# A change to a kernel

A Trainium2 kernel in Tile for eight cores. Each change is traced through the code before it is run; then its result is given, and at the end why.

## The inputs

From the reference program:

~~~python
D_MODEL = 1024
BATCH = 1
SEQ = 1024
DEPTH = 2
GRID_W = 64
CTX_LEN = 256
N_MIXERS = 4
EPS = 1e-6
POOL_WINDOWS = (2, 4, 8, 16)
POOL_GROUPS = 4
POOL_GW = D_MODEL // POOL_GROUPS
LRU_WIDTH = D_MODEL
LRU_BLOCKS = 8
LRU_BW = LRU_WIDTH // LRU_BLOCKS
CONV_W = 4
LRU_C = 8.0
HEAD_DIM = 64
N_Q_HEADS = D_MODEL // HEAD_DIM
N_KV_HEADS = 4
Q_BLOCK = 128
ROPE_THETA = 10000.0
GMLP_HALF = 3 * D_MODEL
GMLP_GROUPS = 4
GMLP_GW = GMLP_HALF // GMLP_GROUPS
GMLP_CHUNK = 128
N_EXPERTS = 16
EXPERT_FF = D_MODEL
CAPACITY_FACTOR = 2
kernel_name = 'hybrid_interleaved_diffusion_block'
~~~

The reference program's inputs, by name, type and shape, before any split over the cores:

~~~text
x: bfloat16 [1, 1024, 1024]
c: bfloat16 [1, 1024]
ctx: bfloat16 [1, 256, 1024]
c_ctx: bfloat16 [1024]
mod_w: bfloat16 [2, 1024, 6144]
mod_b: bfloat16 [2, 6144]
pool_w: bfloat16 [1, 4, 256, 256]
pool_scale: bfloat16 [1, 1024]
lru_w_in: bfloat16 [1, 1024, 2048]
lru_conv_w: bfloat16 [1, 4, 1024]
lru_conv_b: bfloat16 [1, 1024]
lru_wa: bfloat16 [1, 2, 8, 128, 128]
lru_ba: bfloat16 [1, 2, 1024]
lru_wx: bfloat16 [1, 2, 8, 128, 128]
lru_bx: bfloat16 [1, 2, 1024]
lru_lam: bfloat16 [1, 2, 1024]
lru_w_out: bfloat16 [1, 1024, 1024]
attn_w_qkv: bfloat16 [0, 1024, 1536]
attn_q_gain: bfloat16 [0, 64]
attn_k_gain: bfloat16 [0, 64]
attn_w_o: bfloat16 [0, 1024, 1024]
gmlp_w_in: bfloat16 [0, 1024, 6144]
gmlp_ln_g: bfloat16 [0, 3072]
gmlp_ln_b: bfloat16 [0, 3072]
gmlp_w_s: bfloat16 [0, 4, 128, 128]
gmlp_b_s: bfloat16 [0, 4, 128]
gmlp_w_out: bfloat16 [0, 3072, 1024]
moe_router: bfloat16 [2, 1024, 16]
moe_w_gate: bfloat16 [2, 16, 1024, 1024]
moe_w_up: bfloat16 [2, 16, 1024, 1024]
moe_w_down: bfloat16 [2, 16, 1024, 1024]
final_gain: bfloat16 [1024]
~~~

## The kernel

This version passes the check below. Parts that the changes do not touch are left out, as marked.

~~~python
from concourse import bass, mybir
from concourse.masks import make_identity
BF = mybir.dt.bfloat16
F32 = mybir.dt.float32
F16 = mybir.dt.float16
I32 = mybir.dt.int32
ACT = mybir.ActivationFunctionType
ALU = mybir.AluOpType
AX = mybir.AxisListType
A8 = ("core_a", "core_b", "hbm")
A4 = ("core_a", "core_b")
GROUPS = [list(range(8))]
EPS = 1e-6
PACE = 3
def input_shard_spec():
    return {
        "x": (None, None, A4),
        "ctx": (None, None, A4),
        "mod_w": (None, None, A8),
        "mod_b": (None, A8),
        "pool_w": (None, A4, None, "hbm"),
        "pool_scale": (None, A8),
# ... lines 23 to 34 left out
def kernel(tc, ins, outs):
    nc = tc.nc
    V, S, P, PE, SY = nc.vector, nc.scalar, nc.gpsimd, nc.tensor, nc.sync
# ... lines 38 to 40 left out
    dep_sync = mybir.DependencyInfo(mybir.DependencyClass.Sync, mybir.DependencyReason.DATA)
    def allgather(dst, src, pattern="R p f -> S p R f", rearrange=False, stream=None):
        with tc.collective(replica_groups=GROUPS, shared_outs=[dst], sems=1, stream=stream) as cc:
            (r,) = cc.sems
            kw = {"rearrange": pattern} if rearrange else {"repeat": pattern}
            inc = cc.remote_dma_broadcast_einops(dst, src, remote_sem=r, **kw)
            cc.wait_inc(r, inc, acquire=[dst])
    dep_order = mybir.DependencyInfo(mybir.DependencyClass.NoSync, mybir.DependencyReason.DATA)
    phase_ops, phase_load = [], []
    def table(name):
        ld = S.preload_act_table_set(name)
        for o in phase_ops:
            tc.add_manual_dep(ld.ins, o.ins.name, dep_order, reason="table phase")
        phase_ops.clear()
        phase_load[:] = [ld]
    def act(*a, **k):
        o = S.activation(*a, **k)
        if phase_load:
            tc.add_manual_dep(o.ins, phase_load[0].ins.name, dep_order, reason="table phase")
        phase_ops.append(o)
        return o
    LNEXP, EXPS, SILU = "natural_log_exp_and_others", "exp_and_others", "silu_and_others"
    from contextlib import ExitStack
    with ExitStack() as st:
        cst = st.enter_context(tc.sbuf_pool(name="cst", bufs=1))
        wp = st.enter_context(tc.sbuf_pool(name="wp", bufs=1))
        per = st.enter_context(tc.sbuf_pool(name="per", bufs=1))
        psp = st.enter_context(tc.psum_pool(name="psp", bufs=7))
        scopes = []
        iok = cst.tile([128, 1024], F16, name="iok")
        P.iota(iok[:], [[1, 1024]], base=0, channel_multiplier=0, allow_small_or_imprecise_dtypes=True)
        wps = st.enter_context(tc.psum_pool(name="wps", bufs=1))
        wtile = wps.tile([128, 512], F32, name="wtile")
        def warm(n, after):
            for q in range(n):
                o = PE.matmul(wtile[:], lhsT=iok[:, 0:128], rhs=iok[:, 0:512], start=True, stop=True)
                tc.add_manual_dep(o.ins, after.ins.name, dep_order if q else dep_sync, reason="warm clock")
                after = o
        def push(name):
            p = tc.sbuf_pool(name=name, bufs=1, reuse_waits="tile")
            scopes.append(p)
            return p.__enter__()
        def pop():
            scopes.pop().__exit__(None, None, None)
        pA = push("pA")
        def ps(dt=F32):
            t = psp.tile([128, 512 if dt == F32 else 1024], dt, name="ps", tag="ps")
            return t
        table(LNEXP)
        rowc = cst.tile([16, 128], BF, name="rowc")
# ... lines 91 to 93 left out
        def load_mod(l, dma):
            mw[l] = wp.tile([128, 8, 768], BF, name=f"mw{l}", tag="w", bufs=5)
            for k in range(0, 8, 2):
                dma(mw[l][:, k:k + 2, :], ins["mod_w"][l].rearrange("(k p) n -> p k n", p=128)[:, k:k + 2, :])
        load_mod(0, lambda o, i: SY.dma_start(out=o, in_=i))
        mb = cst.tile([1, 2, 768], BF, name="mb")
        SY.dma_start(out=mb[0:1, :, :], in_=ins["mod_b"][:, :].unsqueeze(0))
        half = pid_s % 2
        rows = cst.tile([16, 128], BF, name="rows")
        V.memset(rows[:], 0.0)
        xo = pA.tile([128, 10, 128], BF, name="xo")
        SY.dma_start(out=xo[:, 0:8, :], in_=ins["x"][0, :, bass.ds(half * 128, 128)].rearrange("(i p) c -> p i c", p=128))
        SY.dma_start(out=xo[:, 8:10, :], in_=ins["ctx"][0, :, bass.ds(half * 128, 128)].rearrange("(i p) c -> p i c", p=128))
        xg = pA.tile([128, 10, 256], BF, name="xg", tag="t20a")
        SY.dma_start(out=xg[:, 0:8, :], in_=ins["x"][0].rearrange("(i p) c -> p i c", p=128))
        SY.dma_start(out=xg[:, 8:10, :], in_=ins["ctx"][0].rearrange("(i p) c -> p i c", p=128))
        pw = cst.tile([128, 2, 128], BF, name="pw")
        SY.dma_start(out=pw[:], in_=ins["pool_w"][0, 0].rearrange("(h p) d -> p h d", p=128))
        rtb = cst.tile([128, 2, 8, 16], BF, name="rtb")
# ... lines 113 to 116 left out
        def paced(dst, src):
            d = SY.dma_start(out=dst, in_=src)
            if gate:
                tc.add_manual_dep(d.ins, gate[-1].ins.name, dep_sync, reason="hold weight loads")
            if len(chain) >= PACE:
                tc.add_manual_dep(d.ins, chain[-PACE].ins.name, dep_sync, reason="pace weight loads")
            chain.append(d)
        W = {}
        def load_expert(l, e, names=("moe_w_gate", "moe_w_up", "moe_w_down")):
            for nm in names:
                last = e == 1 and nm == "moe_w_down"
                t = wp.tile([128, 8, 1024], BF, name=f"{nm}{l}{e}", tag="g" if last else "w", bufs=1 if last else 5)
                src = ins[nm][l, e].rearrange("(k p) n -> p k n", p=128)
                for k in range(0, 8, 2):
                    paced(t[:, k:k + 2, :], src[:, k:k + 2, :])
                W[l, e, nm] = t
        rt = cst.tile([128, 2, 16], F32, name="rt")
        V.tensor_copy(rt[:], rtb[:, :, bass.ds(pid_v, 1), :].rearrange("p l o e -> p l (o e)"))
        idF = cst.tile([128, 128], F32, name="idF")
        make_identity(nc, idF[:])
        idB = cst.tile([128, 128], BF, name="idB")
# ... lines 138 to 140 left out
        colc = cst.tile([128, 16], F32, name="colc")
        V.tensor_copy(colc[:], pt[:, 0:16])
        sil = cst.tile([128, 8, 4], BF, name="sil")
        sf = cst.tile([128, 2, 8], F32, name="sf")
        sfv = sf[:].rearrange("p s k -> p (s k)")
        act(sfv, colc[:], ACT.Exp, scale=-1.0)
        V.tensor_scalar(sfv, sfv, 1.0, None, op0=ALU.add)
# ... lines 148 to 151 left out
        idH = cst.tile([128, 128], F16, name="idH")
        V.tensor_copy(idH[:], idF[:])
        Dt = pA.tile([128, 128], F32, name="Dt")
        P.iota(Dt[:], [[-1, 128]], base=0, channel_multiplier=1, allow_small_or_imprecise_dtypes=True)
        ip = cst.tile([128, 1], F32, name="ip")
        P.iota(ip[:], [[0, 1]], base=0, channel_multiplier=1, allow_small_or_imprecise_dtypes=True)
        P.dma_start(out=rows[11:12, :], in_=ins["pool_scale"][:, :])
        P.dma_start(out=rows[0:4, :], in_=ins["lru_conv_w"][0])
        P.dma_start(out=rows[4:5, :], in_=ins["lru_conv_b"][:, :])
        P.dma_start(out=rows[5:7, :], in_=ins["lru_ba"][0])
        P.dma_start(out=rows[7:9, :], in_=ins["lru_bx"][0])
        P.dma_start(out=rows[9:11, :], in_=ins["lru_lam"][0])
        P.dma_start(out=rows[12:13, :], in_=ins["final_gain"][:].unsqueeze(0))
        trl = pA.tile([128, 128], F32, name="trl")
        V.tensor_scalar(trl[:], Dt[:], 0.0, None, op0=ALU.is_lt)
        onesB = cst.tile([128, 128], BF, name="onesB")
        V.memset(onesB[:], 1.0)
        halfB = cst.tile([128, 1], BF, name="halfB")
        V.memset(halfB[:], 0.5)
        onesF = cst.tile([8, 128], F32, name="onesF")
        V.memset(onesF[:], 1.0 / 1024.0)
        ones128 = cst.tile([128, 128], F32, name="ones128")
        P.memset(ones128[:], 1.0)
        one7 = cst.tile([128, 1], F32, name="one7")
        V.memset(one7[:], 1.0 + 2.0 ** -23)
        kct = cst.tile([128, 8], I32, name="kct")
        for i in range(8):
            V.memset(kct[:, i:i + 1], ((7 - i) << 2) | 2)
        kc = cst.tile([128, 2], I32, name="kc")
        V.tensor_copy(kc[:, 0:1], kct[:, bass.ds(pid_v, 1)])
        V.tensor_copy(kc[:, 1:2], kct[:, bass.ds(pid_v // 4, 1)])
        tmask = cst.tile([128, 128], I32, name="tmask")
        V.tensor_scalar(tmask[:], trl[:], -2.0, -1.0, op0=ALU.mult, op1=ALU.add)
        sel = {}
        for T in (10, 8):
            q = 2 * T
            sel[T] = cst.tile([3 * q, q], BF, name=f"sel{T}")
            V.tensor_tensor(sel[T][:], idB[0:3 * q, 0:q], idB[0:3 * q, q:2 * q], op=ALU.add)
            V.tensor_tensor(sel[T][:], sel[T][:], idB[0:3 * q, 2 * q:3 * q], op=ALU.add)
        epsc = cst.tile([128, 1], F32, name="epsc")
        V.memset(epsc[:], EPS)
        bsel = cst.tile([1, 4], BF, name="bsel")
        V.memset(bsel[:], 0.0)
        V.memset(bsel[0:1, 0:2], 1.0)
        ext = cst.tile([128, 10, 2, 4], F16, name="ext")
# ... lines 197 to 201 left out
        wtab = cst.tile([128, 4], F32, name="wtab")
        for g in range(4):
            V.memset(wtab[:, g:g + 1], float(2 ** g))
        wh = cst.tile([128, 1], F32, name="wh")
        V.tensor_copy(wh[:], wtab[:, bass.ds(pid_v // 2, 1)])
        nwh = cst.tile([128, 1], F32, name="nwh")
        V.tensor_scalar(nwh[:], wh[:], -1.0, None, op0=ALU.mult)
        w2 = cst.tile([128, 1], F32, name="w2")
        V.tensor_scalar(w2[:], wh[:], 2.0, None, op0=ALU.mult)
        band = {}
        for dj in (-1, 0, 1):
            sh = pA.tile([128, 128], F32, name=f"bsh{dj}", tag="bsh")
            V.tensor_scalar(sh[:], Dt[:], float(128 * dj), None, op0=ALU.add)
            g0 = pA.tile([128, 128], F32, name=f"bg{dj}", tag="bg")
            V.tensor_scalar(g0[:], sh[:], nwh[:, 0:1], None, op0=ALU.is_ge)
            bb = pA.tile([128, 128], BF, name=f"band{dj}")
            if dj == 0:
                bf = pA.tile([128, 128], F32, name="bandf")
                V.scalar_tensor_tensor(bf[:], sh[:], wh[:, 0:1], g0[:], op0=ALU.is_lt, op1=ALU.mult)
                nw2 = pA.tile([128, 1], F32, name="nw2")
# ... lines 222 to 226 left out
        cnt = pA.tile([128, 3], F32, name="cnt")
        V.tensor_scalar(cnt[:, 0:1], ip[:], wh[:, 0:1], wh[:, 0:1], op0=ALU.min, op1=ALU.add)
        V.tensor_copy(cnt[:, 1:2], w2[:])
        rp = pA.tile([128, 1], F32, name="rp")
        V.tensor_scalar(rp[:], ip[:], -1.0, 128.0, op0=ALU.mult, op1=ALU.add)
        V.tensor_scalar(cnt[:, 2:3], rp[:], wh[:, 0:1], wh[:, 0:1], op0=ALU.min, op1=ALU.add)
        invc = pA.tile([128, 3], F32, name="invc")
        V.reciprocal(invc[:], cnt[:])
        dcnt = pA.tile([128, 3], F32, name="dcnt")
        V.tensor_scalar(dcnt[:], cnt[:], -1.0, w2[:, 0:1], op0=ALU.mult, op1=ALU.add)
        dfirst = pA.tile([128, 128], BF, name="dfirst")
        V.tensor_scalar(dfirst[:], idF[:], dcnt[:, 0:1], None, op0=ALU.mult)
        dlast = pA.tile([128, 128], BF, name="dlast")
        V.tensor_scalar(dlast[:], idF[:], dcnt[:, 2:3], None, op0=ALU.mult)
        cols = cst.tile([128, 16], F32, name="cols")
        rbias = [cst.tile([128, 2, 16], F32, name=f"rbias{l}") for l in range(2)]
        def router_bias(l, after, wk):
            n = 2 - l
            tmp = wk.tile([128, 2, 8, 16], F32, name=f"rbt{l}", tag="rbt")
            for q in range(n):
                P.tensor_tensor(tmp[:, q], rtb[:, l], modall[l][:, 24:32, q:q + 1].to_broadcast([128, 8, 16]), op=ALU.mult)
            for m in (4, 2, 1):
                P.tensor_tensor(tmp[:, 0:n, 0:m], tmp[:, 0:n, 0:m], tmp[:, 0:n, m:2 * m], op=ALU.add)
            pb_ = ps()
            for q in range(n):
                o = PE.matmul(pb_[:, 16 * q:16 * q + 16], lhsT=ones128[:], rhs=tmp[:, q, 0, :], start=True, stop=True, skip_group_check=True)
                tc.add_manual_dep(o.ins, after.ins.name, dep_order, reason="behind the critical products")
            V.tensor_copy(rbias[l][:, 0:n, :], pb_[:, 0:16 * n].rearrange("p (s e) -> p s e", e=16))
        rws = {}
        def router_weight(l):
            if l not in rws:
                sc2 = cst.tile([128, 2], F32, name=f"sc2{l}")
                V.tensor_scalar(sc2[:], own[l][:, 4, :], 1.0, None, op0=ALU.add)
                rws[l] = cst.tile([128, 2, 16], F32, name=f"rw{l}")
                for q in range(2 - l):
                    V.tensor_scalar(rws[l][:, q, :], rt[:, l, :], sc2[:, q:q + 1], None, op0=ALU.mult)
            return rws[l]
        def channel_columns():
            pt2 = ps(BF)
            PE.transpose(pt2[:, 0:16], rows[:], idB[0:16, 0:16])
            V.tensor_copy(cols[:], pt2[:, 0:16])
# ... lines 268 to 272 left out
        modall = [None, None]
        own = [None, None]
        g2 = [None, None]
        def modulation(l, after=None):
            pm = ps()
            for k in range(8):
                for b in range(6):
                    o = PE.matmul(pm[:, 4 * b:4 * b + 4], lhsT=mw[l][:, k, 128 * b:128 * b + 128], rhs=sil[:, k, :],
                              start=(k == 0 and b == 0), stop=False, skip_group_check=True)
                    if after is not None:
                        tc.add_manual_dep(o.ins, after.ins.name, dep_order, reason="behind the critical products")
# ... lines 284 to 286 left out
            ms = cst.tile([128, 6, 4], F32, name=f"ms{l}", tag="ms")
            V.tensor_copy(ms[:], pm[:, 0:24].rearrange("p (b s) -> p b s", s=4))
            msum = cst.tile([128, 12], F32, name=f"msum{l}", tag="msum")
            V.tensor_tensor(msum[:].rearrange("p (b s) -> p b s", s=2), ms[:, :, 0:2], ms[:, :, 2:4], op=ALU.add)
            ma = cst.tile([128, 8, 12], F32, name=f"modall{l}")
            allgather(ma[:], msum[:], stream="m")
            modall[l] = ma.rearrange("p r (b s) -> p (r b) s", s=2)
            ow = cst.tile([128, 6, 2], F32, name=f"own{l}")
            ow16 = cst.tile([128, 2], F32, name=f"own16{l}")
# ... lines 296 to 302 left out
        xT = pA.tile([128, 2, 1280], BF, name="xT")
# ... lines 304 to 313 left out
        ss0 = pA.tile([128, 10], F32, name="ss0")
        sqd = pA.tile([128, 128], F32, name="sqd")
        for i in range(10):
            S.activation(sqd[:], xo[:, i, :], ACT.Square, scale=1.0 / 32.0, accum_out=ss0[:, i:i + 1])
        ss0g = pA.tile([128, 8, 10], F32, name="ss0g")
        allgather(ss0g[:], ss0[:])
        rs0 = pA.tile([128, 10], F32, name="rs0")
        V.tensor_reduce(rs0[:], ss0g[:].rearrange("p r i -> p i r"), axis=AX.X, op=ALU.add)
        def rstd(t, src=None):
            act(t, t if src is None else src, ACT.Ln, bias=epsc[:, 0:1])
            act(t, t, ACT.Exp, scale=-0.5)
        channel_columns()
        rstd(rs0[:])
        gcol = pA.tile([128, 2], F32, name="gcol")
# ... lines 328 to 333 left out
        gbc = pA.tile([128, 2, 128], F32, name="gbc")
        S.copy(gbc[:], pg[:, 0:256].rearrange("p (s d) -> p s d", s=2))
        sc1g = pA.tile([128, 2, 2], F32, name="sc1g")
        V.tensor_scalar(sc1g[:], modall[0][:, bass.ds((pid_v // 2) * 2 + 8, 2), :], 1.0, None, op0=ALU.add)
        whi = pA.tile([128, 2, 2, 128], BF, name="whi")
        wlo = pA.tile([128, 2, 2, 128], BF, name="wlo")
        wf = pA.tile([128, 2, 2, 128], F32, name="wf")
# ... lines 341 to 345 left out
        uf = pA.tile([128, 10, 128], F32, name="uf", tag="t5a")
        uhi = pA.tile([128, 10, 128], BF, name="uhi")
        ulo = pA.tile([128, 10, 128], BF, name="ulo")
# ... lines 349 to 363 left out
        x1 = per.tile([128, 10, 128], F32, name="x1", tag="xtm")
# ... lines 365 to 390 left out
        def transpose_f32(dst3, src_of, n):
            for b in range(0, n, 4):
                m = min(4, n - b)
                pt_ = ps()
                for i in range(b, b + m):
                    PE.transpose(pt_[:, 128 * (i - b):128 * (i - b) + 128], src_of(i), idF[:])
                V.tensor_copy(dst3[:, b:b + m, :], pt_[:, 0:128 * m].rearrange("p (i d) -> p i d", d=128))
        def moe_front(l, T, xtm, xTf, wk, xs, xs_pool, more):
            nb = 2 if T == 10 else 1
            hs = wk.tile([128, T, 128], F16, name=f"hs{l}", tag="hs")
            hg = wp.tile([128, 8, T, 128], F16, name=f"hg{l}", tag="g")
            L = wk.tile([128, nb, 17], F32, name=f"L{l}", tag="L")
            if l == 0:
                rw = router_weight(l)
                M = wk.tile([128, 8, nb, 17], F32, name=f"M{l}", tag="M")
                sqc = wk.tile([128, 2], F32, name=f"sqc{l}", tag="sqc")
                pl = ps()
                for i in range(T):
                    lgm = PE.matmul(pl[:, 16 * i:16 * i + 16], lhsT=xTf[:, 128 * i:128 * i + 128], rhs=rw[:, 1 if i >= 8 else 0, :], start=True, stop=True)
                sq = wk.tile([128, 128], F32, name=f"sq{l}", tag="sq")
                for i in range(T):
                    S.activation(sq[:], xtm[:, i, :], ACT.Square, scale=1.0 / 32.0, accum_out=M[:, i, 0, 16:17] if i < 8 else sqc[:, i - 8:i - 7])
                V.tensor_copy(M[:, :, 0, 0:16], pl[:, 0:128].rearrange("p (i e) -> p i e", e=16))
                if nb == 2:
                    for h in range(2):
                        V.tensor_copy(M[:, 4 * h:4 * h + 4, 1, 0:16], pl[:, 128 + 16 * h:144 + 16 * h].unsqueeze(1).to_broadcast([128, 4, 16]))
                        V.tensor_copy(M[:, 4 * h:4 * h + 4, 1, 16], sqc[:, h:h + 1].to_broadcast([128, 4]))
                mg = wk.tile([128, 8, nb * 17], F32, name=f"mg{l}", tag="mg")
                allgather(mg[:], M[:].rearrange("p i s e -> p i (s e)"), "R p S f -> S p R f", rearrange=True)
                if l == 0:
                    router_bias(0, lgm, wk)
                V.tensor_reduce(L[:].rearrange("p i e -> p (i e)"), mg[:].rearrange("p r f -> p f r"), axis=AX.X, op=ALU.add)
            else:
                rwf = wk.tile([128, 8, 16], F32, name="rwf")
                sc2f = wk.tile([128, 8], F32, name="sc2f")
                V.tensor_scalar(sc2f[:], modall[1][:, 32:40, 0], 1.0, None, op0=ALU.add)
                V.tensor_tensor(rwf[:], rtb[:, 1], sc2f[:].unsqueeze(2).to_broadcast([128, 8, 16]), op=ALU.mult)
                x3oT = wk.tile([128, 8, 128], F32, name="x3oT")
                transpose_f32(x3oT[:], lambda i: xtm[:, i, :], 8)
                pl = ps()
                for k in range(8):
                    PE.matmul(pl[:, 0:16], lhsT=x3oT[:, k, :], rhs=rwf[:, k, :], start=(k == 0), stop=(k == 7))
                V.tensor_tensor(L[:, 0, 16:17], ss3[:, 0:1], ss3[:, 1:2], op=ALU.add)
                V.tensor_copy(L[:, 0, 0:16], pl[:, 0:16])
            Gs = wk.tile([128, nb, 17], F32, name=f"Gs{l}", tag="Gs")
            rstd(Gs[:, :, 16], L[:, :, 16])
            lg = wk.tile([128, nb, 16], F32, name=f"lg{l}", tag="lg")
            for s in range(nb):
                V.scalar_tensor_tensor(lg[:, s, :], L[:, s, 0:16], Gs[:, s, 16:17], rbias[l][:, s, :], op0=ALU.mult, op1=ALU.add)
            mx = wk.tile([128, nb], F32, name=f"mx{l}", tag="mx")
            V.tensor_reduce(mx[:], lg[:], axis=AX.X, op=ALU.max)
            V.tensor_tensor(lg[:], lg[:], mx[:].unsqueeze(2).to_broadcast([128, nb, 16]), op=ALU.subtract)
            ex = wk.tile([128, nb, 16], F32, name=f"ex{l}", tag="ex")
            sm = wk.tile([128, nb], F32, name=f"sm{l}", tag="sm")
            for s in range(nb):
                act(ex[:, s, :], lg[:, s, :], ACT.Exp, accum_out=sm[:, s:s + 1])
            table(SILU)
            V.reciprocal(sm[:], sm[:])
            for s in range(nb):
                gi = Gs[:, s, 0:16].bitcast(I32)
                V.tensor_scalar(Gs[:, s, 0:16], ex[:, s, :], 1e-25, sm[:, s:s + 1], op0=ALU.max, op1=ALU.mult)
                gk = V.tensor_scalar(gi, gi, ~31, kc[:, s:s + 1], op0=ALU.bitwise_and, op1=ALU.bitwise_or)
            G = wk.tile([128, 8, nb, 17], F32, name=f"G{l}", tag="G")
            allgather(G[:].rearrange("p r s e -> p r (s e)"), Gs[:].rearrange("p s e -> p (s e)"))
            k3 = wk.tile([128, 3, 2, T], F32, name=f"k3{l}", tag="k3")
            kh = k3[:].rearrange("p h e i -> p (h e i)").bitcast(BF)[:, 1:12 * T:2]
# ... lines 457 to 462 left out
            if l == 1:
                P.tensor_scalar(hs[:], xtm[:], Gs[:, 0, 16:17], 1.0, op0=ALU.mult, op1=ALU.mult)
            for i in range(T if l == 0 else 0):
                rcol = G[:, i, 0, 16:17] if i < 8 else G[:, 4 * (i - 8), 1, 16:17]
                P.tensor_scalar(hs[:, i, :], xtm[:, i, :], rcol, 1.0, op0=ALU.mult, op1=ALU.mult)
            allgather(hg[:].rearrange("p r i d -> p r (i d)"), hs[:].rearrange("p i d -> p (i d)"))
            if l == 1:
                allgather(xTf[:], xtm[:], "R p S f -> S p R f", rearrange=True, stream="x")
            if l == 0:
                gate.append(gk)
            km = wk.tile([128, 2, T], F32, name=f"km{l}", tag="km")
            V.tensor_scalar(km[:].bitcast(I32), keyi, 3, None, op0=ALU.bitwise_xor)
            gt = wk.tile([128, 2, T], F32, name=f"gt{l}", tag="gt")
# ... lines 476 to 478 left out
            R = wk.tile([6 * T, 128], BF, name=f"R{l}", tag="R")
# ... lines 480 to 482 left out
            NA = 3
            racc = wk.tile([128, 2, NA], F32, name=f"racc{l}", tag="racc")
            sbs = []
            for e in range(2):
                sb = wk.tile([128, T * 128], F32, name=f"sb{l}{e}", tag=f"t5{'ab'[e]}")
                sbs.append(sb)
                for b in range(0, T, 4):
                    m = min(4, T - b)
                    pbk = ps()
                    for i in range(b, b + m):
                        lbk = PE.matmul(pbk[:, 128 * (i - b):128 * (i - b) + 128], lhsT=sel[T][:, e * T + i:e * T + i + 1].to_broadcast([6 * T, 128]), rhs=R[:], start=True, stop=True)
                    V.tensor_tensor(sb[:, 128 * b:128 * (b + m)].bitcast(I32).rearrange("p (i t) -> p i t", t=128), pbk[:, 0:128 * m].bitcast(I32).rearrange("p (i t) -> p i t", t=128),
                                    tmask[:].unsqueeze(1).to_broadcast([128, m, 128]), op=ALU.bitwise_and)
            for e in range(2):
                sb = sbs[e]
# ... lines 498 to 503 left out
                for j, t0, t1 in rows_:
                    n = 128 * (t1 - t0)
                    if j < NA:
                        C = wk.tile([128, 1024], BF, name=f"C{l}{e}{j}", tag="Ca", bufs=3)
                        cmp = S.activation(C[:, 0:n], sb[:, 128 * t0:1024], ACT.Sign, scale=-1.0, bias=km[:, e, j:j + 1], accum_out=racc[:, e, j:j + 1])
                    else:
                        C = wk.tile([128, 128 * (8 - NA)], BF, name=f"C{l}{e}{j}", tag="C", bufs=4)
                        cmp = V.tensor_scalar(C[:, 0:n], sb[:, 128 * t0:128 * t1], km[:, e, j:j + 1], None, op0=ALU.is_lt)
                    cm = None
                    for i in range(t0 + 1 if j < NA else t0, t1):
                        cm = PE.matmul(pc[:, e * T + i:e * T + i + 1], lhsT=C[:, 128 * (i - t0):128 * (i - t0) + 128], rhs=halfB[:] if j < NA else onesB[:, 0:1],
                                  start=first[0], stop=(j in (7, 9)), skip_group_check=True)
                        first[0] = False
                    if e == 1 and cm is not None and j in (0, 1, 3, 4, 5):
                        warm(1, cm)
                if e == 0:
                    gate.append(cmp)
# ... lines 521 to 526 left out
            rk = wk.tile([128, 2, T], F32, name=f"rk{l}", tag="rk")
            V.tensor_scalar(rk[:, :, 0:NA], racc[:], -0.5, 511.0, op0=ALU.mult, op1=ALU.add)
            V.tensor_tensor(rk[:, :, 1:NA], rk[:, :, 1:NA], pc[:, 0:2 * T].rearrange("p (e i) -> p e i", e=2)[:, :, 1:NA], op=ALU.add)
            V.tensor_scalar(rk[:, :, NA:8], pc[:, 0:2 * T].rearrange("p (e i) -> p e i", e=2)[:, :, NA:8], 64.0 * NA, None, op0=ALU.add)
            if T == 10:
                V.tensor_copy(rk[:, :, 8:10], pc[:, 0:2 * T].rearrange("p (e i) -> p e i", e=2)[:, :, 8:10])
            Sl = xs_pool.tile([128, 8, 256], F16, name=f"Sl{l}")
            for i in range(8):
                for e in range(2):
                    V.tensor_scalar(Sl[:, i, 128 * e:128 * e + 128], iok[:, 0:128], rk[:, e, i:i + 1], None, op0=ALU.is_equal)
            Sc = None
            if T == 10:
                Sc = xs_pool.tile([128, 2, 64], F16, name=f"Sc{l}")
                for i in range(2):
                    for e in range(2):
                        V.tensor_scalar(Sc[:, i, 32 * e:32 * e + 32], iok[:, 0:32], rk[:, e, 8 + i:9 + i], None, op0=ALU.is_equal)
            scp = wk.tile([128, 8, 2], F32, name=f"scp{l}", tag="scp")
            V.tensor_scalar(scp[:], modall[l][:, 32:40, :], 1.0, None, op0=ALU.add)
            pds = [ps() for _ in range(4)]
            for i in range(8):
                for c in range(4):
                    PE.matmul(pds[c][:, 0:256], lhsT=hg[:, c, i, :] if l == 0 else hg[:, i, c, :], rhs=Sl[:, i, :], start=(i == 0), stop=(i == 7), skip_group_check=True)
            for c in range(8):
                if c < 4:
                    pd = pds[c]
                else:
                    pd = ps()
                    for i in range(8):
                        PE.matmul(pd[:, 0:256], lhsT=hg[:, c, i, :] if l == 0 else hg[:, i, c, :], rhs=Sl[:, i, :], start=(i == 0), stop=(i == 7), skip_group_check=True)
                if T == 10:
                    pdc = ps()
                    for i in range(2):
                        PE.matmul(pdc[:, 0:64], lhsT=hg[:, c, 8 + i, :], rhs=Sc[:, i, :], start=(i == 0), stop=(i == 1))
                    V.tensor_scalar(xs[:, c, :, 128:160], pdc[:, 0:64].rearrange("p (e n) -> p e n", e=2), scp[:, c, 1:2], modall[l][:, 24 + c, 1:2], op0=ALU.mult, op1=ALU.add)
                if c % 4 == 3:
                    V.tensor_scalar(xs[:, c, :, 0:128], pd[:, 0:256].rearrange("p (e n) -> p e n", e=2), scp[:, c, 0:1], modall[l][:, 24 + c, 0:1], op0=ALU.mult, op1=ALU.add)
# ... lines 563 to 565 left out
        def slots(l, T, S1, S1c, ig, idg, wk):
# ... lines 567 to 573 left out
            exs = wk.tile([128, 3, 4], F32, name=f"exs{l}", tag="exs")
# ... lines 575 to 581 left out
        def moe_ffn(l, T, xs, ig, idg, yg, wk):
            NS = 160 if T == 10 else 128
            ys = wk.tile([128, 8, 384], F16, name=f"ys{l}", tag="ys")
            ST = wk.tile([128, 16, 1024], F16, name=f"ST{l}", tag="ST")
            STc = None
            todo = [(2 * r + e, r, e) for e in range(2) for r in range(8)]
            if T == 10:
                STc = wk.tile([64, 8, 256], F16, name="STc")
                V.memset(ys[64:128, :, 256:384], 0.0)
                yct = wk.tile([128, 8, 64], F16, name=f"yct{l}", tag="yct")
            for e in range(2):
                wg, wu, wd = (W[l, e, nm] for nm in ("moe_w_gate", "moe_w_up", "moe_w_down"))
                mt = wk.tile([128, 8, NS], F16, name=f"mt{l}{e}", tag="mt", bufs=2)
                for f in range(8):
# ... lines 596 to 600 left out
                    sg = wk.tile([128, NS], F32, name=f"sg{l}{e}{f}", tag="sg", bufs=2)
# ... lines 602 to 629 left out
        def moe(l, T, xtm, xTf, yg, more):
            NS = 160 if T == 10 else 128
            pM = push(f"pM{l}")
            xs = pM.tile([128, 8, 2, NS], F16, name=f"xs{l}")
            ig = pM.tile([128, 2, 3], F32, name=f"ig{l}")
            idg = pM.tile([128, 8, 3], F32, name=f"idg{l}")
            pF = push(f"pF{l}")
            Sl, Sc = moe_front(l, T, xtm, xTf, pF, xs, pM, more)
            pop()
            pG = push(f"pG{l}")
            slots(l, T, Sl, Sc, ig, idg, pG)
            return moe_ffn(l, T, xs, ig, idg, yg, pG)
        pop()
        x1T = per.tile([128, 1280], F32, name="x1T", tag="xT0")
        transpose_f32(x1T[:].rearrange("p (i d) -> p i d", d=128), lambda i: x1[:, i, :], 10)
        yg = per.tile([128, 8, 384], F16, name="yg0", tag="yg")
        win = cst.tile([128, 2, 8, 128], BF, name="win")
        wax = cst.tile([128, 2, 2, 128], BF, name="wax")
        def rest_of_weights():
            load_expert(0, 0, ("moe_w_up", "moe_w_down"))
            load_expert(0, 1, ("moe_w_gate", "moe_w_up"))
            wsrc = ins["lru_w_in"][0].rearrange("(k p) n -> p k n", p=128)
            paced(win[:, 0, :, :], wsrc[:, :, bass.ds(pid_s * 128, 128)])
            paced(win[:, 1, :, :], wsrc[:, :, bass.ds(pid_s * 128 + 1024, 128)])
            paced(wax[:, 0, :, :], ins["lru_wa"][0, :, 0].rearrange("d i j -> i d j"))
            paced(wax[:, 1, :, :], ins["lru_wx"][0, :, 0].rearrange("d i j -> i d j"))
            load_expert(0, 1, ("moe_w_down",))
        k4 = cst.tile([128, 2, 2], F32, name="k4")
        la = cst.tile([128, 2], F32, name="la")
        lb = cst.tile([128, 2], F32, name="lb")
# ... lines 660 to 666 left out
        hb = cst.tile([128, 4], F32, name="hb")
        V.tensor_scalar(hb[:], cols[:, 5:9], 0.5, None, op0=ALU.mult)
        lnh = cst.tile([128, 1], F32, name="lnh")
        V.memset(lnh[:], -0.6931471805599453)
        ST, STc = moe(0, 10, x1, x1T, yg, rest_of_weights)
        gate.clear()
        load_expert(1, 0, ("moe_w_gate", "moe_w_up"))
        sc11 = cst.tile([128, 2], F32, name="sc11")
        V.tensor_scalar(sc11[:], own[1][:, 1, :], 1.0, None, op0=ALU.add)
        sh1b = cst.tile([128, 8, 2], BF, name="sh1b")
# ... lines 677 to 681 left out
        zb = cst.tile([128, 2, 2], F32, name="zb")
        V.tensor_copy(zb[:], pz[:, 0:4].rearrange("p (j s) -> p j s", s=2))
        dg = cst.tile([128, 4, 128], BF, name="dg")
        for k in range(4):
            V.tensor_scalar(dg[:, k, :], idF[:], cw[:, k:k + 1], None, op0=ALU.mult)
        wk = push("pH")
        x2T = x1T
        h1 = {c0: wk.tile([128, n // 2 + n // 128], I32, name=f"h1{c0}") for c0, n in ((1024, 256), (0, 512), (512, 512))}
        h1gl = wp.tile([128, 2, 8, 260], I32, name="h1gl", tag="g")
        h1gc = per.tile([128, 8, 130], I32, name="h1gc", tag="h1gc")
        h1g = {1024: h1gc[:], 0: h1gl[:, 0], 512: h1gl[:, 1]}
        router_bias(1, lzb, wk)
        CH = ((1024, 256, 1), (0, 512, 0), (512, 512, 0))
        acc = {}
        for e in range(2):
            for (c0, n, s) in (CH[1], CH[0], CH[2]):
# ... lines 698 to 710 left out
                sq2 = wk.tile([128, 512], BF, name=f"sq2{c0}", tag="sq2")
# ... lines 712 to 723 left out
        wk = push("pC")
        rsb = wk.tile([128, 1280], F32, name="rsb", tag="t5a")
        table(LNEXP)
        nrlast, prlast, wos = [], [], []
        def rs_of(c0, n):
            m = n // 128
            rc = wk.tile([128, 4], F32, name=f"rc{c0}")
            o = V.tensor_reduce(rc[:, 0:m], h1g[c0][:, :, n // 2:n // 2 + m].bitcast(F32).rearrange("p r i -> p i r"), axis=AX.X, op=ALU.add)
            if nrlast:
                tc.add_manual_dep(o.ins, nrlast[-1].ins.name, dep_order, reason="pieces in order")
            rstd(rc[:, 0:m])
            rh = wk.tile([128, 2, 4], BF, name=f"rh{c0}")
# ... lines 736 to 743 left out
            if c0 == 512:
                gate.append(o)
                wof = wp.tile([128, 8, 1024], BF, name="wof", tag="g")
# ... lines 747 to 751 left out
        zx = wk.tile([128, 1290], BF, name="zx")
        for (o, m, q) in ((0, 2, 1), (258, 3, 1), (261, 2, 0), (1287, 3, 0)):
            V.tensor_scalar(zx[:, o:o + m], zb[:, 1, q:q + 1].to_broadcast([128, m]), -1.0, None, op0=ALU.mult)
        cwz = wk.tile([128, 2], F32, name="cwz")
# ... lines 756 to 759 left out
        yv = wk.tile([128, 1024], BF, name="yv")
        zoff = {1024: 2, 0: 263, 512: 775}
        def z_of(c0, n, jj):
            pzz = ps()
            for k in range(8):
                o = PE.matmul(pzz[:, 0:n], lhsT=win[:, jj, k, :], rhs=h1g[c0][:, k, 0:n // 2].bitcast(BF), start=(k == 0), stop=(k == 7))
                if prlast:
                    tc.add_manual_dep(o.ins, prlast[-1].ins.name, dep_order, reason="pieces in order")
# ... lines 768 to 771 left out
            zt = wk.tile([128, 512], F32, name=f"zt{c0}", tag="zt", bufs=2)
            V.tensor_tensor(zt[:, 0:n], pzz[:, 0:n], rsb[:, c0:c0 + n], op=ALU.mult)
            return zt
        xr = wk.tile([128, 1280], BF, name="xr")
        tr = [wk.tile([128, 1280], F32, name=f"tr{d}") for d in range(2)]
        e2 = [wk.tile([128, 1280], F32, name=f"e2{d}") for d in range(2)]
        ti = [wk.tile([128, 1280], BF, name=f"ti{d}") for d in range(2)]
        mu = [wk.tile([128, 1280], BF, name=f"mu{d}") for d in range(2)]
        def conv(c0, n):
            o = 2 if c0 == 1024 else 263 + c0
            pcv = ps()
            for k in range(4):
                PE.matmul(pcv[:, 0:n], lhsT=dg[:, k, :], rhs=zx[:, o - 2 + k:o - 2 + k + n], start=(k == 0), stop=(k == 3))
            sl = slice(c0, c0 + n)
            q = 1 if c0 == 1024 else 0
            V.tensor_scalar(xr[:, sl], pcv[:, 0:n], cwz[:, q:q + 1], None, op0=ALU.add)
        def gates(c0, n):
            sl = slice(c0, c0 + n)
            for which, dst in ((0, tr), (1, ti)):
                for d in range(2):
                    pgt = ps()
                    PE.matmul(pgt[:, 0:n], lhsT=wax[:, which, d, :], rhs=xr[:, sl], start=True, stop=True)
                    act(dst[d][:, sl], pgt[:, 0:n], ACT.Tanh, scale=0.5, bias=hb[:, 2 * which + d:2 * which + d + 1])
            for d in range(2):
                act(tr[d][:, sl], tr[d][:, sl], ACT.Exp, scale=k4[:, 0, d:d + 1], bias=k4[:, 0, d:d + 1])
                V.tensor_tensor(e2[d][:, sl], tr[d][:, sl], tr[d][:, sl], op=ALU.mult)
                V.scalar_tensor_tensor(ti[d][:, sl], ti[d][:, sl], 1.0, xr[:, sl], op0=ALU.add, op1=ALU.mult)
        def gelu(c0, n):
            zt = z_of(c0, n, 0)
            zts.append(zt)
            zq = wk.tile([128, 512], F32, name=f"zq{c0}", tag="zq", bufs=2)
            V.tensor_scalar(zt[:], zt[:], zb[:, 0, 0:1], None, op0=ALU.add)
            G = P if c0 == 0 else V
            G.tensor_tensor(zq[:], zt[:], zt[:], op=ALU.mult)
            G.tensor_scalar(zq[:], zq[:], 0.044715, 1.0, op0=ALU.mult, op1=ALU.add)
            G.tensor_tensor(zq[:], zq[:], zt[:], op=ALU.mult)
            zts.append(zq)
        def gelu_end(c0, n, zt, zq):
            act(zq[:], zq[:], ACT.Tanh, scale=0.7978845608028654)
            P.tensor_scalar(zq[:], zq[:], 0.5, 0.5, op0=ALU.mult, op1=ALU.add)
            P.tensor_tensor(yv[:, c0:c0 + n], zq[:], zt[:], op=ALU.mult)
# ... lines 813 to 830 left out
        hc = [wk.tile([128, 256], F32, name=f"hc{d}") for d in range(2)]
        hv = [wk.tile([128, 1024], F32, name=f"hl{d}") for d in range(2)]
        oy = wk.tile([128, 1024], BF, name="oy")
        oyA = wk.tile([128, 8, 128], BF, name="oyA")
        x2t = per.tile([128, 8, 128], F32, name="x2t", tag="xtm")
        transpose_f32(x2t[:], lambda i: x2T[:, 128 * i:128 * i + 128], 8)
        x2o = wk.tile([128, 8, 128], F32, name="x2o")
        allgather(x2o[:], x2t[:], "R p S f -> S p R f", rearrange=True, stream="x")
        g1r = wk.tile([128, 8, 128], F32, name="g1r", tag="t5a")
        for h in range(2):
            pg1 = ps()
            for k in range(4):
                PE.matmul(pg1[:, 128 * k:128 * k + 128], lhsT=modall[1][:, 16 + 4 * h + k, 0:1].to_broadcast([128, 128]), rhs=idF[:], start=True, stop=True)
            V.tensor_copy(g1r[:, 4 * h:4 * h + 4, :], pg1[:].rearrange("p (k d) -> p k d", d=128))
        def send_oy(q):
            sl = slice(512 * q, 512 * q + 512)
            hs_ = wk.tile([128, 512], BF, name=f"hsum{q}", tag="zq", bufs=2)
            V.tensor_tensor(hs_[:], hv[0][:, sl], hv[1][:, sl], op=ALU.add)
            return V.tensor_tensor(oy[:, sl], hs_[:], yv[:, sl], op=ALU.mult)
        for q in range(3):
            for d in range(2):
                c0, n = ((1024, 256), (0, 512), (512, 512))[q] if d == 0 else ((1024, 256), (512, 512), (0, 512))[q]
                sl = slice(c0, c0 + n)
                act(e2[d][:, sl], e2[d][:, sl], ACT.Ln, scale=-1.0, bias=one7[:, 0:1])
                act(mu[d][:, sl], e2[d][:, sl], ACT.Exp, scale=0.5, bias=lnh[:, 0:1])
                V.tensor_tensor(ti[d][:, sl], ti[d][:, sl], mu[d][:, sl], op=ALU.mult)
                a_, u_ = tr[d][:, sl], ti[d][:, sl]
# ... lines 858 to 865 left out
                if d == 0:
                    sc = V.tensor_tensor_scan(dst, a_, u_, init, op0=ALU.mult, op1=ALU.add)
                    if q == 2:
                        warm(10, send_oy(1))
                else:
                    V.tensor_tensor_scan(dst[:, ::-1], a_[:, ::-1], u_[:, ::-1], init, op0=ALU.mult, op1=ALU.add)
        send_oy(0)
        allgather(oyA[:], oy[:].rearrange("p (s t) -> p s t", t=128), "R p S f -> S p R f", rearrange=True)
        x3o = per.tile([128, 8, 128], F32, name="x3o", tag="xT0")
        ss3 = cst.tile([128, 2], F32, name="ss3")
        for h in range(2):
            pw_ = ps()
            for k in range(8):
                PE.matmul(pw_[:], lhsT=oyA[:, k, :], rhs=wos[0][:, k, 512 * h:512 * h + 512], start=(k == 0), stop=(k == 7))
            hh = slice(4 * h, 4 * h + 4)
            V.tensor_tensor(x3o[:, hh, :], pw_[:].rearrange("p (k d) -> p k d", d=128), g1r[:, hh, :], op=ALU.mult)
            V.tensor_tensor(x3o[:, hh, :], x3o[:, hh, :], x2o[:, hh, :], op=ALU.add)
            S.activation(g1r[:, hh, :], x3o[:, hh, :], ACT.Square, scale=1.0 / 32.0, accum_out=ss3[:, h:h + 1])
        pop()
        x3 = per.tile([128, 8, 128], F32, name="x3", tag="xtm")
        yg = per.tile([128, 8, 384], F16, name="yg1", tag="yg")
        ST, _ = moe(1, 8, x3o, x3, yg, lambda: load_expert(1, 1))
        table(LNEXP)
        wk = push("pZ")
        gp = ps()
        PE.matmul(gp[:, 0:128], lhsT=g2[1][:, 0:1].to_broadcast([128, 128]), rhs=idF[:], start=True, stop=True)
        PE.matmul(gp[:, 128:256], lhsT=gain.to_broadcast([128, 128]), rhs=idF[:], start=True, stop=True)
        gb2 = wk.tile([128, 2, 128], F32, name="gb2")
        S.copy(gb2[:], gp[:, 0:256].rearrange("p (s d) -> p s d", s=2))
        fo = wk.tile([128, 2, 260], I32, name="fo")
        fog = wp.tile([128, 8, 2, 260], I32, name="fog", tag="g")
        ft = wk.tile([128, 8, 128], F32, name="ft", tag="t5a")
        sq = wk.tile([128, 128], F32, name="sqf", tag="sq")
        pfs = [ps(), ps()]
        for e in range(2):
            for b in range(2):
                pf = pfs[b]
                for i in range(4):
                    for r in range(8):
                        t0 = (4 * b + i) * 128
                        PE.matmul(pf[:, 128 * i:128 * i + 128], lhsT=ST[:, 2 * r + e, t0:t0 + 128], rhs=yg[:, r, 128 * e:128 * e + 128],
                                  start=(e == 0 and i == 0 and r == 0), stop=(e == 1 and r == 7), skip_group_check=True)
                if e == 0:
                    continue
                bs = slice(4 * b, 4 * b + 4)
                V.tensor_tensor(ft[:, bs, :], pf[:].rearrange("p (i d) -> p i d", d=128), gb2[:, 0:1, :].to_broadcast([128, 4, 128]), op=ALU.mult)
                V.tensor_tensor(ft[:, bs, :], ft[:, bs, :], x3[:, bs, :], op=ALU.add)
                fsum = fo[:, b, 256:260].bitcast(F32)
# ... lines 914 to 917 left out
        fr = wk.tile([128, 8], F32, name="fr")
        for b in range(2):
# ... lines 920 to 922 left out
            for i in range(4):
                ob = wk.tile([128, 8, 128], BF, name=f"ob{b}{i}", tag="ob", bufs=4)
# ... lines 925 to 930 left out
~~~

## The check

Each version is built for the chip and then run in the instruction-level simulator with its race detector on. The run must end, and the outputs must be finite and agree with the reference within bounds. A version can fail by a data race, a semaphore race, a deadlock, NaN or inf, wrong values, a read of memory that it has not written, or a refusal by the build. The simulator fills memory that was never written with NaN and refuses most reads of bytes that still belong to an earlier tile. Tile gives a tile its slot at its first write; tiles of one tag take their slots in the order in which the code first writes them, while other ready work may be reordered; a deadlock over slots is found when the kernel is built. The race detector takes semaphore waits and drains, with what follows from them, as order. Queue order serves between TensorE's matmuls and transposes, except in the row-tile case below; on another engine it does not order a compute instruction's write after an earlier compute instruction's read, whatever the distance. It also counts as data races, when nothing orders them, two engines on one PSUM bank and 32-partition quadrant, reads included; two matmuls from different row tiles of one tiling mode into one bank and quadrant; and two Pool instructions in which different Q7 cores both read or both write the same 16 partitions, the cores being counted from each operand's start partition. A wait on an engine's compute instruction covers its earlier compute instructions. Most reads of SBUF or PSUM bytes last written under another tensor's name are refused, padding included.

## Change 1, to the kernel above

~~~diff
--- before.py
+++ after.py
@@ -425,13 +425,14 @@
                 sc2f = wk.tile([128, 8], F32, name="sc2f")
                 V.tensor_scalar(sc2f[:], modall[1][:, 32:40, 0], 1.0, None, op0=ALU.add)
                 V.tensor_tensor(rwf[:], rtb[:, 1], sc2f[:].unsqueeze(2).to_broadcast([128, 8, 16]), op=ALU.mult)
-                x3oT = wk.tile([128, 8, 128], F32, name="x3oT")
-                transpose_f32(x3oT[:], lambda i: xtm[:, i, :], 8)
                 pl = ps()
                 for k in range(8):
-                    PE.matmul(pl[:, 0:16], lhsT=x3oT[:, k, :], rhs=rwf[:, k, :], start=(k == 0), stop=(k == 7))
-                V.tensor_tensor(L[:, 0, 16:17], ss3[:, 0:1], ss3[:, 1:2], op=ALU.add)
-                V.tensor_copy(L[:, 0, 0:16], pl[:, 0:16])
+                    PE.matmul(pl[:, 16:17], lhsT=sq3[:, k, :], rhs=onesB[:, 0:1], start=(k == 0), stop=(k == 7), skip_group_check=True)
+                for k in range(8):
+                    PE.matmul(pl[:, 0:16], lhsT=xtm[:, k, :], rhs=rwf[:, k, :], start=(k == 0), stop=(k == 7), skip_group_check=True)
+                V.tensor_copy(L[:, 0, :], pl[:, 0:17])
+                x3o = wk.tile([128, 8, 128], F32, name="x3o")
+                transpose_f32(x3o[:], lambda i: xtm[:, i, :], 8)
             Gs = wk.tile([128, nb, 17], F32, name=f"Gs{l}", tag="Gs")
             rstd(Gs[:, :, 16], L[:, :, 16])
             lg = wk.tile([128, nb, 16], F32, name=f"lg{l}", tag="lg")
@@ -461,13 +462,13 @@
             for h in range(2):
                 V.tensor_tensor(k3[:, h + 1].rearrange("p e i -> p (e i)"), k3[:, h].rearrange("p e i -> p (e i)"), kh[:, 2 * T * h:2 * T * h + 2 * T], op=ALU.subtract)
             if l == 1:
-                P.tensor_scalar(hs[:], xtm[:], Gs[:, 0, 16:17], 1.0, op0=ALU.mult, op1=ALU.mult)
+                P.tensor_scalar(hs[:], x3o[:], Gs[:, 0, 16:17], 1.0, op0=ALU.mult, op1=ALU.mult)
             for i in range(T if l == 0 else 0):
                 rcol = G[:, i, 0, 16:17] if i < 8 else G[:, 4 * (i - 8), 1, 16:17]
                 P.tensor_scalar(hs[:, i, :], xtm[:, i, :], rcol, 1.0, op0=ALU.mult, op1=ALU.mult)
             allgather(hg[:].rearrange("p r i d -> p r (i d)"), hs[:].rearrange("p i d -> p (i d)"))
             if l == 1:
-                allgather(xTf[:], xtm[:], "R p S f -> S p R f", rearrange=True, stream="x")
+                allgather(xTf[:], x3o[:], "R p S f -> S p R f", rearrange=True, stream="x")
             if l == 0:
                 gate.append(gk)
             km = wk.tile([128, 2, T], F32, name=f"km{l}", tag="km")
@@ -514,7 +515,7 @@
                         cm = PE.matmul(pc[:, e * T + i:e * T + i + 1], lhsT=C[:, 128 * (i - t0):128 * (i - t0) + 128], rhs=halfB[:] if j < NA else onesB[:, 0:1],
                                   start=first[0], stop=(j in (7, 9)), skip_group_check=True)
                         first[0] = False
-                    if e == 1 and cm is not None and j in (0, 1, 3, 4, 5):
+                    if e == 1 and cm is not None and j in (0, 3, 4):
                         warm(1, cm)
                 if e == 0:
                     gate.append(cmp)
@@ -533,7 +534,7 @@
             Sl = xs_pool.tile([128, 8, 256], F16, name=f"Sl{l}")
             for i in range(8):
                 for e in range(2):
-                    V.tensor_scalar(Sl[:, i, 128 * e:128 * e + 128], iok[:, 0:128], rk[:, e, i:i + 1], None, op0=ALU.is_equal)
+                    (P if i >= 6 else V).tensor_scalar(Sl[:, i, 128 * e:128 * e + 128], iok[:, 0:128], rk[:, e, i:i + 1], None, op0=ALU.is_equal)
             Sc = None
             if T == 10:
                 Sc = xs_pool.tile([128, 2, 64], F16, name=f"Sc{l}")
@@ -832,16 +833,8 @@
         hv = [wk.tile([128, 1024], F32, name=f"hl{d}") for d in range(2)]
         oy = wk.tile([128, 1024], BF, name="oy")
         oyA = wk.tile([128, 8, 128], BF, name="oyA")
-        x2t = per.tile([128, 8, 128], F32, name="x2t", tag="xtm")
-        transpose_f32(x2t[:], lambda i: x2T[:, 128 * i:128 * i + 128], 8)
         x2o = wk.tile([128, 8, 128], F32, name="x2o")
-        allgather(x2o[:], x2t[:], "R p S f -> S p R f", rearrange=True, stream="x")
-        g1r = wk.tile([128, 8, 128], F32, name="g1r", tag="t5a")
-        for h in range(2):
-            pg1 = ps()
-            for k in range(4):
-                PE.matmul(pg1[:, 128 * k:128 * k + 128], lhsT=modall[1][:, 16 + 4 * h + k, 0:1].to_broadcast([128, 128]), rhs=idF[:], start=True, stop=True)
-            V.tensor_copy(g1r[:, 4 * h:4 * h + 4, :], pg1[:].rearrange("p (k d) -> p k d", d=128))
+        allgather(x2o[:], x2T[:, 0:1024].rearrange("p (s t) -> p s t", t=128), "R p S f -> S p R f", rearrange=True, stream="x")
         def send_oy(q):
             sl = slice(512 * q, 512 * q + 512)
             hs_ = wk.tile([128, 512], BF, name=f"hsum{q}", tag="zq", bufs=2)
@@ -865,26 +858,28 @@
                         init = hv[d][:, 511:512] if d == 0 else hv[d][:, 512:513]
                 if d == 0:
                     sc = V.tensor_tensor_scan(dst, a_, u_, init, op0=ALU.mult, op1=ALU.add)
+                    if q == 1:
+                        warm(28, sc)
                     if q == 2:
-                        warm(10, send_oy(1))
+                        send_oy(1)
                 else:
                     V.tensor_tensor_scan(dst[:, ::-1], a_[:, ::-1], u_[:, ::-1], init, op0=ALU.mult, op1=ALU.add)
         send_oy(0)
         allgather(oyA[:], oy[:].rearrange("p (s t) -> p s t", t=128), "R p S f -> S p R f", rearrange=True)
-        x3o = per.tile([128, 8, 128], F32, name="x3o", tag="xT0")
-        ss3 = cst.tile([128, 2], F32, name="ss3")
-        for h in range(2):
-            pw_ = ps()
+        x3oT = per.tile([128, 8, 128], F32, name="x3oT", tag="xT0")
+        sq3 = per.tile([128, 8, 128], BF, name="sq3", tag="xtm")
+        for b in range(8):
+            if b % 4 == 0:
+                pw_ = ps()
+            pb_ = pw_[:, 128 * (b % 4):128 * (b % 4) + 128]
             for k in range(8):
-                PE.matmul(pw_[:], lhsT=oyA[:, k, :], rhs=wos[0][:, k, 512 * h:512 * h + 512], start=(k == 0), stop=(k == 7))
-            hh = slice(4 * h, 4 * h + 4)
-            V.tensor_tensor(x3o[:, hh, :], pw_[:].rearrange("p (k d) -> p k d", d=128), g1r[:, hh, :], op=ALU.mult)
-            V.tensor_tensor(x3o[:, hh, :], x3o[:, hh, :], x2o[:, hh, :], op=ALU.add)
-            S.activation(g1r[:, hh, :], x3o[:, hh, :], ACT.Square, scale=1.0 / 32.0, accum_out=ss3[:, h:h + 1])
+                PE.matmul(pb_, lhsT=wos[0][:, k, 128 * b:128 * b + 128], rhs=oyA[:, k, :], start=(k == 0), stop=(k == 7), skip_group_check=True)
+            V.scalar_tensor_tensor(x3oT[:, b, :], pb_, modall[1][:, 16 + b, 0:1], x2o[:, b, :], op0=ALU.mult, op1=ALU.add)
+            S.activation(sq3[:, b, :], x3oT[:, b, :], ACT.Square, scale=1.0 / 32.0)
         pop()
         x3 = per.tile([128, 8, 128], F32, name="x3", tag="xtm")
         yg = per.tile([128, 8, 384], F16, name="yg1", tag="yg")
-        ST, _ = moe(1, 8, x3o, x3, yg, lambda: load_expert(1, 1))
+        ST, _ = moe(1, 8, x3oT, x3, yg, lambda: load_expert(1, 1))
         table(LNEXP)
         wk = push("pZ")
         gp = ps()
~~~

### Trace

1. The diff, hunk by hunk.
   - Hunk 1 (`moe_front`, l=1): two groups into one `pl` bank, columns 16:17 (`sq3`, `onesB`) and 0:16 (`xtm`, `rwf`). One copy goes to `L`, and a new `x3o` in `wk` is filled by `transpose_f32`. `x3oT` and `ss3` go away here.
   - Hunk 2: `hs` and the stream "x" gather read `x3o` instead of `xtm`.
   - Hunk 3: warm matmuls at j in (0, 3, 4).
   - Hunk 4: `Sl` for i=6,7 is written by Pool.
   - Hunk 5: `x2t` and `g1r` go. `x2o` is gathered straight from `x2T`.
   - Hunk 6: `warm(28, sc)` at q=1; `send_oy(1)` without warm; the output projection is now transposed, with `x3oT` (tag "xT0") and `sq3` (tag "xtm").
   - The `moe(1, ...)` call takes `x3oT`.

2. Layout of `x2o`. The pattern is "R p S f -> S p R f". The source is `x2T[:, 0:1024]` viewed [channel p, S=8, f=128 tokens]. Core S receives [p, R, f], which is channel p of block R for token block S. The old source had tokens on p and channels on f, so the new `x2o` is the per-block transpose of the old one. `x2T` is F32 [128,1280] and `x2o` F32 [128,8,128], so each run is 512 bytes and the dtypes agree. The writers of `x2T` are the earlier combine steps (partly left out), and the removed transposes read the same 1024 columns at the same point. That closes the read.

3. Projection: `PE.matmul(pb_, lhsT=wos[0][:, k, 128 * b:128 * b + 128], rhs=oyA[:, k, :], ...)`. `lhsT` is [in-channel, 128 out-channels] and `rhs` is [in-channel, 128 tokens], giving [out-channel, token]. For b=0 the output columns are 0:128, for b=3 384:512, and b=4 takes a new `ps()`, with b=7 at 384:512 of that one. The gate `modall[1][:, 16 + b, 0:1]` is per-partition for out-channel block b. The old code took index 16+4h+k for the same channels, broadcast along tokens, so the values agree. Adding `x2o[:, b, :]`, also [channel, token], matches.

4. Does a later `start` in the `pw_` bank destroy an earlier block? Block b=0 runs k=0..7 with start at k=0. Block b=1 starts only after that group has stopped. The Trainium skill's PSUM page says `first_mm` clears bits over the bank, not data, and no matmul returns to block 0's columns. Groups are sequential, so finished sums stay.

5. Does the V read of block 0 collide with PE writing block 1 in the same bank? Both touch all four quadrants. Tile serialises any same-bank pair from two engines within a tensor, and `pw_` is one tile for four blocks. PE therefore waits for the `scalar_tensor_tensor` before block 1. This costs time but is ordered.

6. Operand legality of `V.scalar_tensor_tensor(x3oT[:, b, :], pb_, modall..., x2o[:, b, :], ...)`: one tensor input is in PSUM, one in SBUF, the pointer scalar is in SBUF, all start at partition 0, and the output is F32 in SBUF. The VectorE limit of one PSUM tensor input is kept. `S.activation(sq3[:, b, :], ...)` writes BF without an accumulator, so no low-precision accumulation is present. Square was used without a table switch before too, in the removed line.

7. Slots. `per` tag "xT0" (bufs 1): `x1T` (also `x2T`), then `x3oT`. The first write of `x3oT` consumes `x2o`, whose gather sends from `x2T`, and every `x2T` read is earlier in code. Could the release wait on `x3oT`? The sends need only peers' `x2o`, which does not depend on `x3oT`, so no cycle. Tag "xtm": `x1`, `sq3`, `x3`. `x1` is last seen read in layer 0. `sq3` takes 2 KiB of a 5 KiB slot. `x3` is first written by the stream "x" gather, after the 8 `sq3` matmuls in code order. Peers writing into `x3` wait for its acquisition, which needs only those matmuls. Closed.

8. The `pl` groups. The first: `pl[:, 16:17]` sums `sq3[:, k, :]` against ones over k=0..7. With scale 1/32, squares are x²/1024, so the total is the mean over 1024 channels per token, what `ss3[:,0]+ss3[:,1]` held. The second: `pl[:, 0:16]` with `lhsT=xtm[:, k, :]`, now [channel, token], against `rwf[:, k, :]`, as the old local `x3oT` did. Its k=0 start clears the bits of column 16 after that group's k=7.

   Could the scheduler interleave the two? If the second start fell between k=3 and k=4 of the first, column 16 would be overwritten. Same-bank TensorE pairs of one tile get queue order, which holds the code's order, and MATMULs complete in order. No row tiling applies (K=128). Then `L[:, 0, :]` [128,17] copies `pl[:, 0:17]`, with all 17 columns written.

9. Does BF rounding of the squares harm the result? Each rounds by at most about 2^-9 relative. Averaged over 1024 terms, the mean moves by a few 1e-5, and rstd by half that. `oyA` and `wos` feed the same token through BF products already, at about 1e-3. A routing swap at a near tie is conceivable, yet far rarer than from those products. No failure follows.

10. `x3o` in `moe_front`: `transpose_f32(x3o[:], lambda i: xtm[:, i, :], 8)` gives [token, block, channel], the old `x3o` layout. PE transposes are F32 with `idF`, and two banks come from seven. Its size equals the removed `x3oT`'s in pF (4 KiB), so space does not grow. Python scope: `x3o` is assigned in the l=1 branch and used only under `l == 1`. `sq3` is a closure variable set before `moe(1, ...)`.

11. `x3o` is now in pF, which is popped while the stream "x" send may still read it. A pG tile over those bytes waits for the send, with pG pushed with `reuse_waits="tile"` too. The send needs peers' `x3` slots, freed by the `sq3` matmuls, none of which lies behind pG. Closed.

12. Pool `Sl` for i=6,7: operands are `iok[:, 0:128]` F16, `rk[:, e, i:i+1]` F32 and `Sl` F16, all in SBUF from partition 0. Each Q7 core touches only its own 16 partitions, so no cross-core pair arises. `rk` comes from V and Tile places the wait. No PSUM is read. The Trainium skill does not list which compare operations Pool's tensor_scalar takes, so a refusal of `is_equal` remains a small risk. Integers up to 1024 are exact in F16, so the comparison is exact.

13. `warm(28, sc)`: at q=1, d=0, `sc` is the scan just issued. The first matmul waits on it, and the other 27 are chained by NoSync. They read `iok` and write `wtile`, whose bank no printed line reads. `sc` depends on no later PE work, so the edges run forward. Dropping warms at j=1 and 5, and the 10 after `send_oy(1)`, removes no wait that any buffer needs, since Tile tracks those separately. `send_oy(1)` stands at the same place, after the scans for columns 512:1024.

14. Removed blocks. `g1r` shared tag "t5a" in pC with `rsb`, which is now alone there. `x2t` was read only by the gather. Printed readers of `ss3`, the old `x3o` and `g1r` are all replaced. Lines 858 to 865 are left out, but the visible part only sets scan inits.

15. Weighing. The layout change is consistent from `x2o` through `x3oT` back to `x3o`. The riskiest new access is the second start in the `pl` bank beside column 16, closed by the code order of TensorE writes to one bank and by clearing bits, not data. Next comes the V read of `pw_` between groups, closed by Tile's bank serialisation. A build refusal over Pool's `is_equal` is the main remainder. The forecast is a pass.

Verdict before the run: it passes the check (chance of passing: 82 in 100).

### Result

The version passed the check.

## Why change 1 passed

A near version was refused by the build:

~~~text
ValueError: Not enough space for pool "pC" with 68.25 kb per partition, max_allocated=0 in MemoryType.SB. There was 67.8125 kb per partition left
Pool allocated at kernel.py:98
~~~

From that version to this one:

~~~diff
--- before.py
+++ after.py
@@ -868,5 +868,5 @@
         allgather(oyA[:], oy[:].rearrange("p (s t) -> p s t", t=128), "R p S f -> S p R f", rearrange=True)
         x3oT = per.tile([128, 8, 128], F32, name="x3oT", tag="xT0")
-        sq3 = cst.tile([128, 8, 128], BF, name="sq3")
+        sq3 = per.tile([128, 8, 128], BF, name="sq3", tag="xtm")
         for b in range(8):
             if b % 4 == 0:
~~~

The place nearest to breaking is SBUF space. The new square buffer must outlive pC: its writes come before the `pop()`, and its matmuls run later inside `moe_front`. So here it is kept outside pC.

The near version put it in `cst` as `sq3 = cst.tile([128, 8, 128], BF, name="sq3")`. That is 8 x 128 x 2 = 2048 bytes per partition, held for the whole kernel. The build then refused pC: 68.25 kb wanted, 67.8125 kb left, 0.4375 kb (448 bytes) short. The failing pool is the scoped one, not `cst`.

The passing line is `sq3 = per.tile([128, 8, 128], BF, name="sq3", tag="xtm")`. Tag "xtm" already has a slot sized by `x1`, 10 x 128 x 4 = 5120 bytes, so `sq3` adds nothing and pC has 2 - 0.4375 = 1.5625 KiB to spare by this arithmetic. The deciding rule is the language's: tiles of one tag share slots sized to the largest; the message gives the limit.

The slot is free in time: `x1`, its earlier tile, is last seen read in layer 0, the change deletes `x2t`, which came between, and `x3` follows only after the `sq3` matmuls.

The swapped layout also holds: `rhs=oyA[:, k, :]` gives channel by token, and `x2o` now arrives in that layout.

On a chip. No chip run of this version is shown, and a pass in the simulator leaves that open.

The trace in hindsight. Step 7 decided it: `sq3` takes "2 KiB of a 5 KiB slot", which is 2048 of 5120 bytes, so no space is added. The trace did not ask how little room pC had, the limit the near version met.

Step 13's count stands: 1 + 27 = 28. Step 9 is false in its bound: bf16 keeps 8 significant bits, so even rounding to nearest can move a square by up to about 2^-8 relative, not 2^-9. The averaged effect stays small, so the step's conclusion is unchanged.

The pass settles the step 12 doubt, Pool's `is_equal` at the build, and the step 9 routing doubt for the test's inputs. Steps 2 and 14 lean partly on left-out lines, the combine that writes `x2T` and the scan inits.

To carry over. When a change adds a buffer that must outlive a scoped pool, check whether it takes new bytes in a permanent pool or reuses a tag's existing slot, and whether that slot's earlier tile is finished.
